# A change to a kernel

A Trainium2 kernel in raw Bass. Each change is traced through the code before it is run; then its result is given, and at the end why.

## The inputs

From the reference program:

~~~python
D_MODEL = 1024
BATCH = 1
SEQ = 2048
DEPTH = 1
GRID_W = 64
CTX_LEN = 256
RET_HEAD_DIM = 128
RET_WIDTH = D_MODEL // 2
RET_HEADS = RET_WIDTH // RET_HEAD_DIM
RET_CHUNK = 128
RET_EPS = 1e-5
ROPE_BASE = 10000.0
RWKV_HEAD_DIM = 64
RWKV_WIDTH = D_MODEL // 2
RWKV_HEADS = RWKV_WIDTH // RWKV_HEAD_DIM
DECAY_LORA = 64
ICLR_LORA = 64
GATE_LORA = 128
RWKV_EPS = 64e-5
N_EXPERTS = 16
EXPERT_FF = 1024
CAPACITY_FACTOR = 2
N_MOD = 6
NORM_EPS = 1e-6
STATE_SIZES = (RET_WIDTH, RET_WIDTH, RWKV_WIDTH, RWKV_WIDTH, DECAY_LORA, ICLR_LORA)
QUERY_SIZES = (RET_WIDTH, RET_WIDTH, RWKV_WIDTH, GATE_LORA, 2 * D_MODEL)
STATE_COLS = sum(STATE_SIZES)
IN_COLS = STATE_COLS + sum(QUERY_SIZES)
SHIFT_STATE_COLS = 2 * RWKV_WIDTH + DECAY_LORA + ICLR_LORA
SHIFT_QUERY_COLS = RWKV_WIDTH + GATE_LORA
SHIFT_COLS = SHIFT_STATE_COLS + SHIFT_QUERY_COLS
kernel_name = 'hybrid_retention_rwkv7_ecmoe_dit_layer'
_drawn_inputs = setup_inputs
def setup_inputs(seed: int = 0) -> dict:
    key = jax.random.key(seed)
    ks = iter(jax.random.split(key, 32))
    f32 = jnp.float32
    def nrm(shape, scale):
        return scale * jax.random.normal(next(ks), shape, f32)
    L, D = DEPTH, D_MODEL
    ret_init = jnp.log(-jnp.log1p(-(2.0 ** (-5.0 - jnp.arange(RET_HEADS, dtype=f32)))))
    return {
        'x': nrm((BATCH, SEQ, D), 1.0),
        'c': nrm((BATCH, D), 1.0),
        'ctx': nrm((BATCH, CTX_LEN, D), 1.0),
        'c_ctx': nrm((D,), 1.0),
        'w_mod': nrm((L, D, N_MOD * D), 0.5 * D ** -0.5),
        'b_mod': nrm((L, N_MOD * D), 0.02),
        'norm_g': 1.0 + nrm((L, 4, D), 0.05),
        'w_in': nrm((L, D, IN_COLS), D ** -0.5),
        'ret_log_decay': ret_init[None, None, :] + nrm((L, 2, RET_HEADS), 0.1),
        'ret_gn_g': 1.0 + nrm((L, RET_WIDTH), 0.05),
        'rwkv_mu': jax.random.uniform(next(ks), (L, 2, SHIFT_COLS), f32, 0.0, 0.5),
        'rwkv_k_k': 0.85 + nrm((L, RWKV_WIDTH), 0.05),
        'rwkv_k_a': 1.0 + nrm((L, RWKV_WIDTH), 0.05),
        'rwkv_r_k': nrm((L, RWKV_WIDTH), 0.1),
        'rwkv_w0': jax.random.uniform(next(ks), (L, 2, RWKV_WIDTH), f32, -6.0, 0.0),
        'rwkv_w2': nrm((L, 2, DECAY_LORA, RWKV_WIDTH), 0.5 * DECAY_LORA ** -0.5),
        'rwkv_a0': nrm((L, 2, RWKV_WIDTH), 0.1),
        'rwkv_a2': nrm((L, 2, ICLR_LORA, RWKV_WIDTH), ICLR_LORA ** -0.5),
        'rwkv_g2': nrm((L, GATE_LORA, RWKV_WIDTH), GATE_LORA ** -0.5),
        'rwkv_ln_g': 1.0 + nrm((L, RWKV_WIDTH), 0.05),
        'rwkv_ln_b': nrm((L, RWKV_WIDTH), 0.02),
        'w_br_ret': nrm((L, RET_WIDTH, D), RET_WIDTH ** -0.5),
        'w_br_rwkv': nrm((L, RWKV_WIDTH, D), RWKV_WIDTH ** -0.5),
        'w_out': nrm((L, D, D), D ** -0.5),
        'w_router': nrm((L, D, N_EXPERTS), D ** -0.5),
        'w_gate': nrm((L, N_EXPERTS, D, EXPERT_FF), D ** -0.5),
        'w_up': nrm((L, N_EXPERTS, D, EXPERT_FF), D ** -0.5),
        'w_down': nrm((L, N_EXPERTS, EXPERT_FF, D), EXPERT_FF ** -0.5),
    }
def setup_inputs(seed=0):
    import zlib
    import numpy as np
    out = dict(_drawn_inputs(seed))
    spreads = {}
    factors = {'rwkv_ln_b': 7.867, 'rwkv_a0': 3.592, 'rwkv_w2': 2.667}
    for name, (base, spread) in spreads.items():
        noise = np.random.default_rng([zlib.crc32(name.encode()), seed]).standard_normal(out[name].shape)
        drawn = base * np.exp(spread * noise) if base else spread * noise
        out[name] = jnp.asarray(drawn.astype(out[name].dtype))
    for name, factor in factors.items():
        out[name] = (out[name] * factor).astype(out[name].dtype)
    return out
~~~

## The kernel

This version passes the check below. Parts that the changes do not touch are left out, as marked.

~~~python
from contextlib import ExitStack
import numpy as np
import concourse.bass as bass
from concourse import mybir
F32 = mybir.dt.float32
F32R = mybir.dt.float32r
BF16 = mybir.dt.bfloat16
I32 = mybir.dt.int32
U32 = mybir.dt.uint32
ALU = mybir.AluOpType
ACT = mybir.ActivationFunctionType
AX = mybir.AxisListType
P = 128
D = 1024
KT = D // P
CTX, LAT = 256, 2048
# ... lines 17 to 19 left out
RH, RD = 4, 128
WH, WD = 8, 64
HALF = 512
NE, CAP, FF = 16, 256, 1024
# ... lines 24 to 27 left out
ds = bass.ds
Z_RK, Z_RV, Z_K, Z_V, Z_WA, Z_GD, Z_RQ, Z_R, Z_RG, Z_MG = 0, 4, 8, 12, 16, 17, 18, 22, 26, 30
NZ = 46
START = 1
class Room:
# ... lines 33 to 38 left out
        done = self.stack.__exit__(*a)
# ... lines 40 to 43 left out
    def sb(self, name, shape, dt=F32):
        return self.stack.enter_context(self.nc.sbuf_tensor(f"{self.tag}__{name}", list(shape), dt))
    def ps(self, name, shape, dt=F32):
        return self.stack.enter_context(self.nc.psum_tensor(f"{self.tag}__{name}", list(shape), dt))
    def sem(self, name, start=None):
        self.sems.append((self.nc.alloc_semaphore(f"{self.tag}__{name}"), self.start if start is None else start))
        return self.sems[-1][0]
    def block(self):
        for sem, start in self.sems:
# ... lines 53 to 57 left out
class Steps:
    def __init__(self, eng, sem, base=0):
        self.eng, self.sem, self.base, self.n = eng, sem, base, 0
    def done(self, ins):
        self.n += 1
        return ins.then_inc(self.sem, 1)
    def wait(self):
        self.eng.wait_ge(self.sem, self.base + self.n + START)
# ... lines 66 to 70 left out
def modulation(nc, T):
    NB, W = MOD // 512, 512
# ... lines 73 to 124 left out
        ident = room.sb("ident", [P, P])
# ... lines 126 to 139 left out
            const_in, ready = r1.sem("const_in"), r1.sem("ready")
# ... lines 141 to 299 left out
def rwkv_channels(nc, T):
    W = TOK + 1
    SEGS = [(0, CTX, 0), (CTX + 1, W, CTX)]
    with Room(nc, "rch", start=0) as room:
        sb, sem = room.sb, room.sem
        ones = sb("ones", [P, P])
# ... lines 306 to 310 left out
        X = [sb(f"X{u}", [P, W + 2]) for u in range(3)]
# ... lines 312 to 319 left out
        const_in, zeroed, keep_ok = sem("const_in"), sem("zeroed"), sem("keep_ok")
        x_in = [sem(f"x_in{u}") for u in range(3)]
        scaled, half, shifted = sem("scaled"), sem("half"), sem("shifted")
        squared, summed, rooted, ks_ok, kka_ok, recip, kkn_ok = [sem(n) for n in (
            "squared", "summed", "rooted", "ks_ok", "kka_ok", "recip", "kkn_ok")]
# ... lines 325 to 486 left out
def rwkv_chunks(nc, T):
# ... lines 488 to 490 left out
    with Room(nc, "rwc") as room:
        sb, sem = room.sb, room.sem
        ident = sb("ident", [P, P])
# ... lines 494 to 506 left out
        sg, L, D, D2, e_bk, e_rho, e_al, av, kd, bb, bon = [sb(n, [P, 4, C]) for n in (
            "sg", "L", "D", "D2", "e_bk", "e_rho", "e_al", "av", "kd", "bb", "bon")]
# ... lines 509 to 515 left out
        H = [sb(f"H{d}", [P, 4, WD]) for d in range(2)]
# ... lines 517 to 521 left out
        XB, TP, TTP = [[room.ps(f"{n}{g}", [P, 512]) for g in range(NG)] for n in ("XB", "TP", "TTP")]
# ... lines 523 to 525 left out
        const_in, const_ok, spent = sem("const_in"), sem("const_ok"), sem("spent")
# ... lines 527 to 532 left out
        S = {n: sem(n) for n in N}
# ... lines 534 to 642 left out
        def _(act):
# ... lines 644 to 674 left out
            def starts(d, at, ahead):
# ... lines 676 to 678 left out
                def turned(j):
# ... lines 680 to 752 left out
        def _(ve):
# ... lines 754 to 824 left out
            def body(i, d, at):
                e = 1 - d
                def state():
# ... lines 828 to 830 left out
                    for o in range(2):
                        r = slice(64 * o, 64 * o + 64)
                        ins = tt(H[e][r, :, :], TP[0][r, 0:256].rearrange("p (q c) -> p q c", q=4), hb[r, :, o, :], ALU.add)
# ... lines 834 to 869 left out
        def _(pe):
# ... lines 871 to 885 left out
            def pairs(q, d, at, ahead):
# ... lines 887 to 925 left out
            def inverse_seed(at):
                pe.wait_ge(S["hadd"], at("hadd") + START)
                pe.wait_ge(S["t32"], at("t32") + START)
                for g in range(NG):
# ... lines 930 to 933 left out
                    mm(TTP[g][:, :], identb[:, :], TTb[:, g, :, :].rearrange("p h c -> p (h c)"), start=True, stop=False,
                       skip_group_check=True).then_inc(S["t0m"], 1)
# ... lines 936 to 952 left out
            def right_side(e, at):
# ... lines 954 to 956 left out
                for q in range(4):
                    mm(f4(PB[0])[:, q, :], AR[e][:, q, 0, :], Hb[e][:, q, :, :].rearrange("p o c -> p (o c)"), start=(q == 0), stop=False,
                       skip_group_check=True)
                for n in range(WH):
                    m = mm(PB[0][:, WD * n:WD * n + WD], BK[e][:, n, 2, :], v_t[e][:, WD * n:WD * n + WD], start=False, stop=True,
                           skip_group_check=True)
# ... lines 963 to 981 left out
            def outputs1(e, at):
                pe.wait_ge(S["rhc"], at("rhc", 1) + START)
                for q in range(4):
                    mm(f4(PB[0])[:, q, :], Hb[e][:, q, :, :].rearrange("p o c -> p (o c)"), AR[e][:, q, 1, :], start=(q == 0), stop=False,
                       skip_group_check=True)
                for n in range(WH):
                    r = slice(64 * (n % 2), 64 * (n % 2) + 64)
                    m = mm(f4(PB[0])[r, n // 2, :], v_t[e][:, WD * n:WD * n + WD], BK[e][:, n, 3, :], start=False, stop=False,
                           skip_group_check=True)
# ... lines 991 to 996 left out
            def outputs2(e, at):
                pe.wait_ge(S["uc"], at("uc", 1) + START)
                for n in range(WH):
                    r = slice(64 * (n % 2), 64 * (n % 2) + 64)
                    m = mm(f4(PB[0])[r, n // 2, :], U[:, WD * n:WD * n + WD], BK[e][:, n, 1, :], start=False, stop=True,
                           skip_group_check=True)
                m.then_inc(S["ym"], 1)
            def state(e, at):
                pe.wait_ge(S["t32"], at("t32", 1) + START)
                for key, val in ((kappa_t, v_t[e]), (beta_t, U)):
                    for n in range(WH):
                        r, c = slice(64 * (n % 2), 64 * (n % 2) + 64), slice(WD * (n // 2), WD * (n // 2) + WD)
                        at_n = slice(WD * n, WD * n + WD)
                        m = mm(TP[0][r, c], key[e][:, at_n], val[:, at_n], start=(key is kappa_t and n < 2), stop=key is beta_t,
                               skip_group_check=True)
# ... lines 1012 to 1049 left out
def rotate(nc, T):
    with Room(nc, "rot") as room:
        sb, sem = room.sb, room.sem
# ... lines 1053 to 1057 left out
        const_in, fa, fb, fo, zero = sem("const_in"), sem("fa"), sem("fb"), sem("fo"), sem("zero")
# ... lines 1059 to 1076 left out
        def _(ve):
            ve.wait_ge(const_in, 32 + START)
            for j, (name, row, q, s, lo) in enumerate(JOBS):
                x1, x2 = x[j % 2]
# ... lines 1081 to 1092 left out
        def _(act):
            for j, (name, row, q, s, lo) in enumerate(JOBS):
# ... lines 1095 to 1097 left out
                for h in range(2):
                    if name == "kTr":
                        ins = act.activation(o[j % 2][h][:, 0:CTX], x[j % 2][h][:, 0:CTX], ACT.Copy, scale=s)
                    else:
                        ins = act.activation(o[j % 2][h][:, 0:CTX], cos[:, 0:CTX], ACT.Copy, scale=0.0)
# ... lines 1103 to 1119 left out
def retention_backward(nc, T):
    C = P
    with Room(nc, "rtb") as room:
        sb, sem = room.sb, room.sem
        ident = sb("ident", [P, P])
# ... lines 1125 to 1128 left out
        spent, const_in, setup, zeroed = sem("spent"), sem("const_in"), sem("setup"), sem("zeroed")
# ... lines 1130 to 1208 left out
def retention_forward(nc, T):
    C = P
    with Room(nc, "rtf") as room:
        sb, sem = room.sb, room.sem
        ident = sb("ident", [P, P])
# ... lines 1214 to 1222 left out
        kp, vp, s_p, o_p, rp, tp = [room.ps(n, [P, RH, C]) for n in ("kp", "vp", "s_p", "o_p", "rp", "tp")]
        spent, stats, const_in, setup, table, ready = sem("spent"), sem("stats"), sem("const_in"), sem("setup"), sem("table"), sem("ready")
# ... lines 1225 to 1316 left out
        def _(ve):
# ... lines 1318 to 1328 left out
            def body(u, f, s):
# ... lines 1330 to 1358 left out
                for h in range(RH):
                    ins = ve.tensor_scalar(on[:, h, :], o_p[:, h, :], mv[:, h, 0:1], rs[:, h:h + 1], ALU.subtract, ALU.mult)
                ins.then_inc(on_ok, 1)
            def gate(u, f):
                ve.wait_ge(o_turned, f + 1 + START)
                ve.wait_ge(y_out[u], (f - u) * 8 + START)
                for h in range(RH):
                    ins = ve.scalar_tensor_tensor(yr[u][:, h, :], tp[:, h, :], gn[:, h:h + 1], gT[u][:, h, :], ALU.mult, ALU.mult)
# ... lines 1367 to 1414 left out
def rwkv_output(nc, T):
    NL, B = LAT // P, 4
    with Room(nc, "rwo") as room:
        sb, sem = room.sb, room.sem
        ident, ln, eps = sb("ident", [P, P]), sb("ln", [P, 2, 4]), sb("eps", [P, 1])
# ... lines 1420 to 1432 left out
         wg_ok, w_ok) = [sem(n) for n in ("const_in", "spent", "be_ok", "ys_ok", "bn", "stats", "aggr", "rooted", "rec",
                                          "yc_ok", "yn_ok", "y_turned", "b_turned", "wn_ok", "wb_ok", "wg_ok", "w_ok")]
# ... lines 1435 to 1508 left out
        def _(act):
            act.wait_ge(const_in, 48 + START)
            with act.Fori(0, NL // B) as i:
                for u in range(B):
# ... lines 1513 to 1518 left out
                    for q in range(4):
                        ins = act.activation(wn[:, q, :], yp[u % 2][:, q, :], ACT.Identity, scale=ln[:, 0, q:q + 1], bias=ln[:, 1, q:q + 1])
# ... lines 1521 to 1542 left out
def branch_products(nc, T):
    W, NB, NM = 512, LAT // 512, KT
    with Room(nc, "brp") as room:
        sb, sem = room.sb, room.sem
# ... lines 1547 to 1621 left out
        def _(ve):
# ... lines 1623 to 1629 left out
            def gates(n, i):
# ... lines 1631 to 1669 left out
def mixer_output(nc, T):
    NL = LAT // P
    with Room(nc, "mxo") as room:
        sb, sem = room.sb, room.sem
# ... lines 1674 to 1676 left out
        m, x, yg, x1, xh = [[sb(f"{n}{u}", [P, KT, P] if n == "m" else [P, D]) for u in range(2)] for n in ("m", "x", "yg", "x1", "xh")]
# ... lines 1678 to 1682 left out
        (const_in, gg_ok, w_hi, w_lo, m_hi, m_lo, made, sums, rooted, rec, sums2, rooted2, rec2, yg_ok, x1_ok, xh_ok, spent) = [sem(n) for n in (
            "const_in", "gg_ok", "w_hi", "w_lo", "m_hi", "m_lo", "made", "sums", "rooted", "rec", "sums2", "rooted2", "rec2", "yg_ok",
            "x1_ok", "xh_ok", "spent")]
# ... lines 1686 to 1728 left out
        def pairs(eng, body):
# ... lines 1730 to 1813 left out
def router(nc, T):
    NL = LAT // P
    with Room(nc, "rou") as room:
        sb, sem = room.sb, room.sem
        ident, wr = sb("ident", [P, P]), sb("wr", [P, KT, NE])
# ... lines 1819 to 1821 left out
        affT = sb("affT", [NE, LAT])
        tp = [room.ps(f"tp{u}", [P, KT, P]) for u in range(2)]
        lg, ap = [[room.ps(f"{n}{u}", s) for u in range(2)] for n, s in (("lg", [P, NE]), ("ap", [NE, P]))]
        x_in = [sem(f"x_in{u}") for u in range(2)]
        (const_in, spent, turned, h_ok, h_rest, made, mx_ok, ex_ok, den_ok, af_ok, a_turned, a_ok, out) = [sem(n) for n in (
            "const_in", "spent", "turned", "h_ok", "h_rest", "made", "mx_ok", "ex_ok", "den_ok", "af_ok", "a_turned", "a_ok", "out")]
        block = room.block()
        @block.sync
        def _(sp):
            sp.dma_start(ident[:, :], T["ident"]).then_inc(const_in, 16)
            sp.dma_start(wr[:, :, :], T["w_router"][0].rearrange("(k p) e -> p k e", p=P)).then_inc(const_in, 16)
            for u in range(2):
                sp.dma_start(x[u][:, :], T["xh"][u * P:(u + 1) * P, :]).then_inc(x_in[u], 16)
            with sp.Fori(0, NL // 2 - 1) as i:
                for u in range(2):
                    at = sp.snap(i * (2 * P) + (2 + u) * P)
                    sp.wait_ge(turned, sp.snap(i * 2 + (u + 1) + START))
                    sp.sem_inc(spent, 1)
                    sp.dma_start(x[u][:, :], T["xh"][ds(at, P), :]).then_inc(x_in[u], 16)
            sp.wait_ge(a_ok, NL + START)
            sp.dma_start(T["affT"], affT[:, :]).then_inc(out, 16)
            sp.wait_ge(out, 16 + START)
        def ahead(eng, move, soft):
            move(0, 0)
            with eng.Fori(0, NL // 2 - 1) as i:
# ... lines 1847 to 1853 left out
        def _(pe):
            pe.wait_ge(const_in, 16 * 2 + START)
            def turn(u, n):
                pe.wait_ge(x_in[u], (n - u) * 8 + 16 + START)
                if not isinstance(n, int):
                    for moved in (h_ok, h_rest):
                        pe.wait_ge(moved, n - 1 + START)
                for k in range(KT):
                    t = pe.transpose(tp[u][:, k, :], x[u][:, k * P:(k + 1) * P], ident[:, :])
                t.then_inc(turned, 1)
# ... lines 1864 to 1872 left out
            def back(u, i, n):
                pe.wait_ge(af_ok, n + 1 + START)
                pe.wait_ge(a_ok, i * 2 + START)
                pe.transpose(ap[u][:, :], af[u][:, :], ident[:, :]).then_inc(a_turned, 1)
            with pe.Fori(0, NL // 2 - 1) as i:
# ... lines 1878 to 1886 left out
        def _(act):
            def move(u, n):
                act.wait_ge(turned, n + 1 + START)
                act.wait_ge(made, max(n - 1, 0) + START if isinstance(n, int) else n - 1 + START)
                act.activation(h[u][:, 0:KT // 2, :], tp[u][:, 0:KT // 2, :], ACT.Copy).then_inc(h_ok, 1)
            def soft(u, n):
                act.wait_ge(mx_ok, n + 1 + START)
                act.wait_ge(af_ok, n + START)
                act.activation(ex[u][:, :], lg[u][:, :], ACT.Exp, bias=mx[:, :], accum_out=den[:, :]).then_inc(ex_ok, 1)
                act.wait_ge(a_turned, n + 1 + START)
                act.activation(affT[:, ds(n * P, P)], ap[u][:, :], ACT.Copy).then_inc(a_ok, 1)
            ahead(act, move, soft)
        @block.vector
        def _(ve):
            def move(u, n):
                ve.wait_ge(turned, n + 1 + START)
                ve.wait_ge(made, max(n - 1, 0) + START if isinstance(n, int) else n - 1 + START)
                ve.tensor_copy(h[u][:, KT // 2:KT, :], tp[u][:, KT // 2:KT, :]).then_inc(h_rest, 1)
            def soft(u, n):
                ve.wait_ge(made, n + 1 + START)
                ve.wait_ge(ex_ok, n + START)
                ve.tensor_reduce(mx[:, :], lg[u][:, :], AX.X, ALU.max, negate=True).then_inc(mx_ok, 1)
                ve.wait_ge(ex_ok, n + 1 + START)
                ve.reciprocal(rden[:, :], den[:, :]).then_inc(den_ok, 1)
                ve.wait_ge(den_ok, n + 1 + START)
                ve.wait_ge(a_turned, max(n - 1, 0) + START if isinstance(n, int) else n - u + START)
                ve.tensor_scalar(af[u][:, :], ex[u][:, :], rden[:, 0:1], None, ALU.mult).then_inc(af_ok, 1)
# ... lines 1914 to 2064 stand in the diff
    ZEROED = 8 * (LAT // P)
    with Room(nc, "exp") as room:
        sb, sem = room.sb, room.sem
        ident, zero = sb("ident", [P, P]), sb("zero", [P, D])
        slots, gates = sb("slots", [P, NE, 2], I32), sb("gates", [P, NE, 2])
        raw = [sb(f"raw{s}", [P, KT, W]) for s in range(2)]
        wh, wl = [[sb(f"{n}{s}", [P, KT, W], F32R) for s in range(2)] for n in ("wh", "wl")]
        xg = [sb(f"xg{t}", [P, D]) for t in range(2)]
        xh, xl = sb("xh", [P, KT, CAP], F32R), sb("xl", [P, KT, CAP], F32R)
        sg, hv = sb("sg", [P, 2, W]), sb("hv", [P, 2, W])
        hh, hl = sb("hh", [P, 8, CAP], F32R), sb("hl", [P, 8, CAP], F32R)
        rows = [[sb(f"rows{u}{t}", [P, D]) for t in range(2)] for u in range(2)]
        offs = [[sb(f"offs{u}{t}", [P, 1], I32) for t in range(2)] for u in range(2)]
        gsc = [sb(f"gsc{u}", [P, 2]) for u in range(2)]
        acc = [room.ps(f"acc{a}", [P, 2, W]) for a in range(3)]
        tp = room.ps("tp", [P, KT, P])
        w_in = [sem(f"w_in{s}") for s in range(2)]
        x_in, added = [[sem(f"{n}{s}", start=0) for s in range(2)] for n in ("x_in", "added")]
        (const_in, zero_ok, w_hi, w_lo, made, turned, x_hi, x_lo, silu_ok, hid_ok, h_turned, h_hi, h_lo, rows_ok,
         lists_ok, spent, spent_v) = [sem(n) for n in ("const_in", "zero_ok", "w_hi", "w_lo", "made", "turned",
                                              "x_hi", "x_lo", "silu_ok", "hid_ok", "h_turned", "h_hi", "h_lo", "rows_ok", "lists_ok", "spent", "spent_v")]
        wx = T["w_x"]
        moe = T["moe"]
        hid_t = tp[:, :, :].rearrange("p (m t) c -> p m (t c)", t=2)
        block = room.block()
        def experts_of(eng, body):
            with eng.Fori(0, NE // 2) as i:
                for u in range(2):
                    body(u, i, i * 2 + u)
# ... lines 2094 to 2101 stand in the diff
                for s in range(2):
                    chunk = sp.snap((i * 2 + (2 + s)) % ALL)
                    sp.wait_ge(w_lo, sp.snap(i * 2 + (s + 1) + START))
                    sp.sem_inc(spent, 1)
                    sp.dma_start(raw[s][:, :, :], wx[ds(chunk, 1)]).then_inc(w_in[s], 16)
            for s in range(2):
                sp.wait_ge(w_in[s], 16 * (ALL // 2 + 1) + START)
        @block.gpsimd
        def _(gp):
            gp.memset(zero[:, :], 0.0).then_inc(zero_ok, 1)
            gp.wait_ge(zero_ok, 1 + START)
            def gather(u):
                for t in range(2):
                    gp.indirect_dma_start(xg[t][:, :], None, T["xh"], bass.IndirectOffsetOnAxis(offs[u][t][:, 0:1], 0)).then_inc(x_in[t], 16)
            gp.wait_ge(lists_ok, 4 + START)
            gather(0)
            for n in range(LAT // P):
                gp.dma_start(moe[n * P:(n + 1) * P, :], zero[:, :]).then_inc(added[n % 2], 16)
            for u in range(2):
                gp.wait_ge(added[u], ZEROED)
            def body(u, i, n):
                gp.wait_ge(turned, n * 2 + 2 + START)
                gp.sem_inc(spent, 1)
                gp.wait_ge(lists_ok, n * 4 + 8 + START)
                gp.sem_inc(spent, 1)
                gather(1 - u)
                gp.wait_ge(rows_ok, n * 2 + 3 + START)
                gp.sem_inc(spent, 1)
                gp.wait_ge(added[1 - u], i * 32 + 32 * u + ZEROED)
                gp.sem_inc(spent, 1)
                for t in range(2):
                    gp.indirect_dma_start(moe, bass.IndirectOffsetOnAxis(offs[u][t][:, 0:1], 0), rows[u][t][:, :], None,
                                          compute_op=ALU.add).then_inc(added[u], 16)
            experts_of(gp, body)
            for u in range(2):
                gp.wait_ge(added[u], 16 * NE + ZEROED)
            for t in range(2):
                gp.wait_ge(x_in[t], 16 * (NE + 1))
        @block.tensor
        def _(pe):
            def turn(t, n):
                pe.wait_ge(x_in[t], n * 16 + 16)
                pe.wait_ge(x_lo, n * 2 + t + START)
                for k in range(KT):
                    m = pe.transpose(tp[:, k, :], xg[t][:, k * P:(k + 1) * P], ident[:, :])
                m.then_inc(turned, 1)
            def turn_hidden(h, n):
                pe.wait_ge(hid_ok, n * 2 + (h + 1) + START)
                pe.wait_ge(h_lo, n * 2 + h + START)
                for m in range(4):
                    for t in range(2):
                        last = pe.transpose(tp[:, 2 * m + t, :], hv[:, t, m * P:(m + 1) * P], ident[:, :])
                last.then_inc(h_turned, 1)
# ... lines 2155 to 2162 left out
            def body(u, i, n):
                pe.wait_ge(x_lo, n * 2 + 2 + START)
                free = [(hid_ok, n * 2), (rows_ok, n * 2), (rows_ok, n * 2 + 1), (silu_ok, n * 2 + 1), (hid_ok, n * 2 + 1), (silu_ok, n * 2 + 2)]
                for j in range(NC):
# ... lines 2167 to 2169 left out
                    if j < 4:
                        for t in range(2):
                            mm = token_rows(a, s, t, 0, 8, xh, xl)
# ... lines 2173 to 2191 left out
        def _(act):
            def move(t, n):
                act.wait_ge(turned, n * 2 + (t + 1) + START)
                act.activation(xh[:, :, t * P:(t + 1) * P], tp[:, :, :], ACT.Copy).then_inc(x_hi, 1)
# ... lines 2196 to 2205 left out
            def body(u, i, n):
                for j in range(NC):
# ... lines 2208 to 2224 left out
                    else:
                        half = j - 4
                        act.wait_ge(added[u], i * 32 + ZEROED)
                        for t in range(2):
                            ins = act.activation(rows[u][t][:, half * W:(half + 1) * W], acc[j % 3][:, t, :], ACT.Copy, scale=gsc[u][:, t:t + 1])
# ... lines 2230 to 2232 left out
        def _(ve):
            def lists(v, n):
# ... lines 2235 to 2275 left out
def output(nc, T):
    NL, B, W = LAT // (2 * P), 4, 2
    with Room(nc, "out") as room:
        sb, sem = room.sb, room.sem
# ... lines 2280 to 2284 left out
        const_in, gg_ok, sums, rooted, rec, mn_ok, o_ok, spent = [sem(n) for n in ("const_in", "gg_ok", "sums", "rooted", "rec", "mn_ok", "o_ok", "spent")]
        block = room.block()
        pairs = lambda t, at: t[ds(at, W * P), :].rearrange("(p s) d -> p s d", s=W)
        @block.sync
        def _(sp):
            def load(u, at):
                sp.dma_start(m[u][:, :, :], pairs(T["moe"], at)).then_inc(rows_in[u], 16)
                sp.dma_start(x[u][:, :, :], pairs(T["x1"], at)).then_inc(rows_in[u], 16)
            load(0, 0)
            sp.dma_start(g2[:, :], T["mod_rows"][0:1, 5 * D:6 * D].to_broadcast([P, D])).then_inc(const_in, 16)
            sp.dma_start(ng[:, :], T["norm_g"][0, 3:4, :].to_broadcast([P, D])).then_inc(const_in, 16)
            for u in range(1, B):
                load(u, u * W * P)
            with sp.Fori(0, NL // B - 1) as i:
                for u in range(B):
# ... lines 2300 to 2302 left out
                    sp.sem_inc(spent, 1)
                    sp.dma_start(pairs(T["out"], here), o[u][:, :, :]).then_inc(out[u], 16)
                    load(u, at)
            for u in range(B):
                sp.wait_ge(o_ok, (NL - B + 1 + u) * W + START)
                sp.dma_start(pairs(T["out"], LAT + (u - B) * W * P), o[u][:, :, :]).then_inc(out[u], 16)
# ... lines 2309 to 2311 left out
        def _(act):
            act.wait_ge(gg_ok, 1 + START)
            with act.Fori(0, NL // B) as i:
                for u in range(B):
                    act.wait_ge(rows_in[u], i * 32 + 32 + START)
                    act.wait_ge(sums, i * (B * W) + u * W + START)
                    for s in range(W):
                        act.activation(sq[s][:, :], m[u][:, s, :], ACT.Square, accum_out=ss[u][:, s:s + 1]).then_inc(sums, 1)
# ... lines 2320 to 2323 left out
        def _(ve):
# ... lines 2325 to 2328 left out
            with ve.Fori(0, NL // B) as i:
                for u in range(B):
# ... lines 2331 to 2338 left out
                    for s in range(W):
                        ve.wait_ge(mn_ok, n * W + (s + 1) + START)
                        ve.tensor_tensor(o[u][:, s, :], mn[s][:, :], x[u][:, s, :], ALU.add).then_inc(o_ok, 1)
def shape_constants():
    f = np.float32
    out = {"ident": np.eye(P, dtype=f)}
    t = np.arange(LAT)
    inv = 10000.0 ** (-np.arange(32, dtype=f) / 32)
    ang = np.concatenate([(t // 64)[:, None] * inv, (t % 64)[:, None] * inv], -1).astype(f)
    out["cosT"] = np.tile(np.cos(ang).T, (2, 1)).astype(f)
    out["sinT"] = np.tile(np.sin(ang).T, (2, 1)).astype(f)
    s, u = np.arange(P)[:, None], np.arange(P)[None, :]
    quad, level, first = np.zeros((P, 2, 4, P), f), np.zeros((P, 2, 6, P), f), np.zeros((P, 2, P), f)
# ... lines 2352 to 2363 left out
    out["head_ones"] = np.kron(np.eye(2), np.ones((64, 64))).astype(f)
    out["head_ones2"] = np.repeat(np.eye(2, dtype=f), 64, 0)
    out["ident2"] = np.tile(np.eye(64, dtype=f), (2, 1))
    scanm = np.ones((P, 4, P), f)
    scanm[:, :, 0] = 0
    out["scanm"] = scanm
    out["tail_pos"] = np.stack([P - 1 - np.arange(P), np.arange(P)], 1).astype(f)
    rel = np.zeros((P, 6, P), f)
    rel[:, 0], rel[:, 1] = np.maximum(u - s, 0), np.maximum(s - u, 0)
    rel[:, 2], rel[:, 3] = u >= s, s >= u
    rel[:, 4], rel[:, 5] = u + 1, P - u
    out["rel"] = rel
# ... lines 2376 to 2382 stand in the diff
    out["token_ids"] = ids
    return out
INPUTS = ("c", "c_ctx", "b_mod", "norm_g", "ret_log_decay", "ret_gn_g", "rwkv_mu", "rwkv_k_k", "rwkv_k_a", "rwkv_r_k", "rwkv_w0",
          "rwkv_w2", "rwkv_a0", "rwkv_a2", "rwkv_g2", "rwkv_ln_g", "rwkv_ln_b", "w_br_ret", "w_br_rwkv", "w_out", "w_router")
# ... lines 2387 to 2393 stand in the diff
    return np.concatenate([pairs, np.arange(HALF, q0), q0 + 3 * HALF + np.arange(P), q0 + pairs, q0 + 2 * HALF + np.arange(HALF),
                           q0 + HALF + np.arange(HALF), q0 + 3 * HALF + P + np.arange(2 * D)])
def layout(a):
    out = {n: a[n] for n in INPUTS}
    out["w_mod"] = a["w_mod"][0].reshape(KT, P, MOD // 512, 512).transpose(2, 1, 0, 3)
    out["tokens"] = np.concatenate([a["ctx"][0], a["x"][0]])
    w = a["w_in"][0][:, columns()].reshape(KT, P, NZ, P).transpose(2, 1, 0, 3)
    out["w_z"] = np.concatenate([w, np.zeros((2, P, KT, P), w.dtype)])
    g, u, d = [a[n][0].reshape(NE, 8, P, 2, 512).transpose(0, 3, 2, 1, 4) for n in ("w_gate", "w_up", "w_down")]
    out["w_x"] = np.stack([g[:, 0], u[:, 0], g[:, 1], u[:, 1], d[:, 0], d[:, 1]], 1).reshape(NE * 6, P, 8, 512)
    out.update(shape_constants())
    return {n: np.ascontiguousarray(v) for n, v in out.items()}
STAGES = (modulation, projection, rwkv_channels, rwkv_chunks, rotate, retention_backward, retention_forward, rwkv_output,
          branch_products, mixer_output, router, choose, experts, output)
def build(nc, arrays):
    T = {n: nc.dram_tensor(f"in_{n}", list(v.shape), I32 if v.dtype == np.int32 else F32, kind="ExternalInput").ap()
# ... lines 2410 to 2416 stand in the diff
def kernel(**inputs):
    import concourse.bacc as bacc
    from concourse.bass_utils import run_bass_kernel_spmd
    arrays = layout({n: np.asarray(v) for n, v in inputs.items()})
    nc = bacc.Bacc("TRN2", target_bir_lowering=False, num_devices=1)
    build(nc, arrays)
    nc.finalize()
    res = run_bass_kernel_spmd(nc, [{f"in_{n}": v for n, v in arrays.items()}], core_ids=[0])
    return res.results[0]["out"].reshape(1, LAT, D)
~~~

## The check

Each version is built for the chip and then run in the instruction-level simulator with its race detector on. The run must end, and the outputs must be finite and agree with the reference within bounds. A version can fail by a data race, a semaphore race, a deadlock, NaN or inf, wrong values, a read of memory that it has not written, or a refusal by the build. The simulator fills memory that was never written with NaN and refuses most reads of bytes that still belong to an earlier tile.

## Change 1, to the kernel above

~~~diff
--- before.py
+++ after.py
@@ -1914,151 +1914,180 @@
             ahead(ve, move, soft)
 def choose(nc, T):
     SEG = LAT // 8
-    NBITS = 30
-    CH = LAT // P
+    ROUNDS = 15
+    HI, LO, NF = 32, 8, 5
+    MAGIC = 1.5 * 2.0 ** 23
     with Room(nc, "cho") as room:
         sb, sem = room.sb, room.sem
         A = sb("A", [P, SEG])
-        bits = sb("bits", [P, NBITS], I32)
+        bits = sb("bits", [P, ROUNDS, 3], I32)
         ident, same, before = sb("ident", [P, P]), sb("same", [P, P]), sb("before", [P, P])
         iota, ids = sb("iota", [P, CAP]), sb("ids", [P, 2, P, 2])
-        iota16 = sb("iota16", [P, CAP], BF16)
+        iota16 = sb("iota16", [P, HI], BF16)
         ge = sb("ge", [P, SEG])
-        t, cand = sb("t", [P, 1], I32), sb("cand", [P, 1], I32)
-        cnt, kept = sb("cnt", [P, 1]), sb("kept", [P, 1])
+        work = [sb(f"work{u}", [P, 4]) for u in range(2)]
+        t, cand = sb("t", [P, 1]), sb("cand", [P, 3], I32)
+        cnt = sb("cnt", [P, 4])
         gt, eq, pre, ok, pick, sel, run, posm = [sb(n, [P, SEG]) for n in ("gt", "eq", "pre", "ok", "pick", "sel", "run", "posm")]
         ones = sb("ones", [P, SEG])
-        cg, ce, cs, need, thr, base = [sb(n, [P, 1]) for n in ("cg", "ce", "cs", "need", "thr", "base")]
-        posT, affT = sb("posT", [P, 2, P]), sb("affT", [P, 2, P])
+        need, thr, base = [sb(n, [P, 1]) for n in ("need", "thr", "base")]
+        affT = sb("affT", [P, 2, P])
         rest = [sb(f"rest{j}", [P, 2, P]) for j in range(2)]
-        info = sb("info", [P, 2, P, 5], BF16)
-        hot = [sb(f"hot{u}", [P, CH, CAP], BF16) for u in range(2)]
-        slots, gates = sb("slots", [P, NE, 2], I32), sb("gates", [P, NE, 2])
-        tot = room.ps("tot", [P, 4])
-        tp = room.ps("tp", [P, 2, 2, P])
-        res = [room.ps(f"res{u}", [P, 2, 8]) for u in range(2)]
-        const_in, out = sem("const_in"), sem("out")
-        (cand_ok, ge_ok, cnt_ok, tot_ok, kept_ok, t_ok, step, summed, turned, moved, hot_ok, found, read, info_ok) = [sem(n) for n in (
-            "cand_ok", "ge_ok", "cnt_ok", "tot_ok", "kept_ok", "t_ok", "step", "summed", "turned", "moved", "hot_ok", "found",
-            "read", "info_ok")]
-        f32 = lambda a: a[:, :].bitcast(F32)
-        listed = sem("listed")
-        parts, two = sb("parts", [P, NE, 2, 5]), sb("two", [P, NE, 2])
+        info = sb("info", [P, NF, 2, P], BF16)
+        shift, big, hi = [sb(n, [P, 2, P]) for n in ("shift", "big", "hi")]
+        hib, lob = sb("hib", [P, 2, P], BF16), sb("lob", [P, 2, P], BF16)
+        hot_hi = sb("hot_hi", [P, 2, P, HI], BF16)
+        hot_lo = sb("hot_lo", [P, 2, P, LO], BF16)
+        told = sb("told", [P, 2, P, NF, LO], BF16)
+        parts, two = sb("parts", [P, 4, NF, LO]), sb("two", [P, 4, LO])
+        slots, gates = sb("slots", [P, 4, LO], I32), sb("gates", [P, 4, LO])
+        tot = room.ps("tot", [P, 8])
+        tp, posT = room.ps("tp", [P, 2, P]), room.ps("posT", [P, 2, P])
+        res = room.ps("res", [P, 4, NF, LO])
+        const_in, a_in, out = sem("const_in"), sem("a_in"), sem("out")
+        (cand_ok, cnt_ok, tot_ok, kept_ok, t_ok, step, prep, summed, a_turned, turned, hot_ok, told_ok, found, listed) = [sem(n) for n in (
+            "cand_ok", "cnt_ok", "tot_ok", "kept_ok", "t_ok", "step", "prep", "summed", "a_turned", "turned", "hot_ok", "told_ok", "found", "listed")]
+        f32 = lambda a: a.bitcast(F32)
         block = room.block()
         @block.sync
         def _(sp):
-            for dst, name in ((ident, "ident"), (same, "same_expert"), (before, "segments_before"), (iota, "iota"), (bits, "bits")):
+            sp.dma_start(A[:, :], T["affT"].rearrange("e (s c) -> (e s) c", s=8)).then_inc(a_in, 16)
+            sp.dma_start(bits[:, :, :], T["bits"]).then_inc(a_in, 16)
+            for dst, name in ((same, "same_expert"), (ident, "ident"), (before, "segments_before"), (iota, "iota")):
                 sp.dma_start(dst[:, :], T[name]).then_inc(const_in, 16)
             sp.dma_start(ids[:, :, :, :], T["token_ids"]).then_inc(const_in, 16)
-            sp.dma_start(A[:, :], T["affT"].rearrange("e (s c) -> (e s) c", s=8)).then_inc(const_in, 16)
-            sp.wait_ge(listed, 1 + START)
-            sp.dma_start(T["slots"], slots[:, :, :]).then_inc(out, 16)
-            sp.dma_start(T["gates"], gates[:, :, :]).then_inc(out, 16)
+            sp.wait_ge(listed, 2 + START)
+            sp.dma_start(T["slots"].rearrange("e (a l) -> (e a) l", l=LO).rearrange("(g p) l -> p g l", p=P), slots[:, :, :]).then_inc(out, 16)
+            sp.dma_start(T["gates"].rearrange("e (a l) -> (e a) l", l=LO).rearrange("(g p) l -> p g l", p=P), gates[:, :, :]).then_inc(out, 16)
             sp.wait_ge(out, 32 + START)
         @block.vector
         def _(ve):
-            st = Steps(ve, step)
-            ve.wait_ge(const_in, 16 * 7 + START)
-            ve.memset(t[:, :], 0)
-            st.done(ve.memset(ones[:, :], 1.0))
+            st, pr = Steps(ve, step), Steps(ve, prep)
+            ve.memset(ones[:, :], 1.0)
+            st.done(ve.memset(work[0][:, :], 0.0))
+            ve.wait_ge(a_in, 32 + START)
             st.wait()
-            with ve.Fori(0, NBITS) as i:
-                ve.wait_ge(t_ok, i + START)
-                ve.tensor_tensor(cand[:, :], t[:, :], bits[:, ds(i, 1)], ALU.bitwise_or).then_inc(cand_ok, 1)
+            def prepare(i):
+                if i == 0:
+                    ve.wait_ge(const_in, 80 + START)
+                    pr.done(ve.tensor_copy(iota16[:, :], iota[:, 0:HI]))
+                if i == 1:
+                    pr.done(ve.tensor_copy(info[:, 0, :, :], ids[:, :, :, 0]))
+                if i == 2:
+                    pr.done(ve.tensor_copy(info[:, 1, :, :], ids[:, :, :, 1]))
+                if i == 3:
+                    ve.wait_ge(a_turned, 1 + START)
+                    pr.done(ve.tensor_copy(affT[:, :, :], tp[:, :, :]))
+                src = (affT, rest[0], rest[1])
+                if i in (4, 6, 8):
+                    pr.wait()
+                    pr.done(ve.tensor_copy(info[:, 2 + (i - 4) // 2, :, :], src[(i - 4) // 2][:, :, :]))
+                if i in (5, 7):
+                    pr.wait()
+                    j = (i - 5) // 2
+                    pr.done(ve.tensor_tensor(rest[j][:, :, :], src[j][:, :, :], info[:, 2 + j, :, :], ALU.subtract))
+            for i in range(ROUNDS):
+                u = i % 2
+                now = work[u][:, 0:1]
+                if i:
+                    ve.wait_ge(t_ok, i + START)
+                ve.tensor_tensor(cand[:, :], now.bitcast(I32).to_broadcast([P, 3]), bits[:, i, :], ALU.bitwise_or).then_inc(cand_ok, 1)
                 ve.wait_ge(cand_ok, i + 1 + START)
-                ve.tensor_scalar(ge[:, :], A[:, :], f32(cand), None, ALU.is_ge).then_inc(ge_ok, 1)
-                ve.wait_ge(ge_ok, i + 1 + START)
-                ve.wait_ge(tot_ok, i + START)
-                ve.tensor_reduce(cnt[:, :], ge[:, :], AX.X, ALU.add).then_inc(cnt_ok, 1)
+                if i:
+                    ve.wait_ge(tot_ok, i + START)
+                for j in range(3):
+                    last = ve.tensor_scalar(ge[:, :], A[:, :], f32(cand[:, j:j + 1]), 0.0, ALU.is_ge, ALU.add, accum_out=cnt[:, j:j + 1])
+                last.then_inc(cnt_ok, 1)
+                prepare(i)
                 ve.wait_ge(tot_ok, i + 1 + START)
-                ve.scalar_tensor_tensor(kept[:, :], tot[:, 0:1], float(CAP), f32(cand), ALU.is_ge, ALU.mult).then_inc(kept_ok, 1)
+                ve.scalar_tensor_tensor(work[u][:, 1:4], tot[:, 0:3], float(CAP), f32(cand[:, :]), ALU.is_ge, ALU.mult).then_inc(kept_ok, 1)
                 ve.wait_ge(kept_ok, i + 1 + START)
-                ve.tensor_tensor(f32(t), f32(t), kept[:, :], ALU.max).then_inc(t_ok, 1)
-            ve.wait_ge(t_ok, NBITS + START)
-            st.done(ve.tensor_scalar(gt[:, :], A[:, :], f32(t), None, ALU.is_gt))
-            st.done(ve.tensor_scalar(eq[:, :], A[:, :], f32(t), None, ALU.is_equal))
+                to = work[1 - u][:, 0:1] if i < ROUNDS - 1 else t[:, :]
+                ve.tensor_reduce(to, work[u][:, :], AX.X, ALU.max).then_inc(t_ok, 1)
+            ve.wait_ge(t_ok, ROUNDS + START)
+            ve.wait_ge(tot_ok, ROUNDS + START)
+            ve.tensor_scalar(gt[:, :], A[:, :], t[:, 0:1], 0.0, ALU.is_gt, ALU.add, accum_out=cnt[:, 0:1]).then_inc(summed, 1)
+            ve.tensor_scalar(eq[:, :], A[:, :], t[:, 0:1], 0.0, ALU.is_equal, ALU.add, accum_out=cnt[:, 1:2]).then_inc(summed, 1)
+            ve.wait_ge(summed, 2 + START)
+            st.done(ve.tensor_tensor_scan(pre[:, :], ones[:, :], eq[:, :], 0.0, ALU.mult, ALU.add))
+            ve.wait_ge(tot_ok, ROUNDS + 1 + START)
+            st.done(ve.tensor_scalar(need[:, :], tot[:, 4:5], -1.0, float(CAP), ALU.mult, ALU.add))
             st.wait()
-            ve.tensor_reduce(cg[:, :], gt[:, :], AX.X, ALU.add).then_inc(summed, 1)
-            ve.tensor_reduce(ce[:, :], eq[:, :], AX.X, ALU.add).then_inc(summed, 1)
-            st.done(ve.tensor_tensor_scan(pre[:, :], ones[:, :], eq[:, :], 0.0, ALU.mult, ALU.add))
-            ve.wait_ge(tot_ok, NBITS + 1 + START)
-            st.done(ve.tensor_scalar(need[:, :], tot[:, 1:2], -1.0, float(CAP), ALU.mult, ALU.add))
+            st.done(ve.tensor_tensor(thr[:, :], need[:, :], tot[:, 5:6], ALU.subtract))
             st.wait()
-            st.done(ve.tensor_tensor(thr[:, :], need[:, :], tot[:, 2:3], ALU.subtract))
-            st.wait()
-            st.done(ve.tensor_scalar(ok[:, :], pre[:, :], thr[:, 0:1], None, ALU.is_le))
-            st.wait()
-            st.done(ve.tensor_tensor(pick[:, :], ok[:, :], eq[:, :], ALU.mult))
+            st.done(ve.scalar_tensor_tensor(pick[:, :], pre[:, :], thr[:, 0:1], eq[:, :], ALU.is_le, ALU.mult))
             st.wait()
             st.done(ve.tensor_tensor(sel[:, :], pick[:, :], gt[:, :], ALU.add))
             st.wait()
-            ve.tensor_reduce(cs[:, :], sel[:, :], AX.X, ALU.add).then_inc(summed, 1)
+            ve.tensor_reduce(cnt[:, 2:3], sel[:, :], AX.X, ALU.add).then_inc(summed, 1)
             st.done(ve.tensor_tensor_scan(run[:, :], ones[:, :], sel[:, :], 0.0, ALU.mult, ALU.add))
-            ve.wait_ge(tot_ok, NBITS + 2 + START)
-            st.done(ve.tensor_copy(base[:, :], tot[:, 3:4]))
+            ve.wait_ge(tot_ok, ROUNDS + 2 + START)
+            st.done(ve.tensor_copy(base[:, :], tot[:, 6:7]))
             st.wait()
             st.done(ve.scalar_tensor_tensor(ok[:, :], run[:, :], base[:, 0:1], sel[:, :], ALU.add, ALU.mult))
             st.wait()
             ve.tensor_scalar(posm[:, :], ok[:, :], 1.0, None, ALU.subtract).then_inc(summed, 1)
             ve.wait_ge(turned, 1 + START)
-            ve.tensor_copy(posT[:, :, :], tp[:, 0, :, :]).then_inc(moved, 1)
-            ve.tensor_copy(affT[:, :, :], tp[:, 1, :, :]).then_inc(moved, 1)
-            st.done(ve.tensor_copy(iota16[:, :], iota[:, :]))
-            ve.tensor_copy(info[:, :, :, 0:2], ids[:, :, :, :]).then_inc(info_ok, 1)
-            ve.wait_ge(moved, 2 + START)
-            for j, src in enumerate((affT, rest[0], rest[1])):
-                st.done(ve.tensor_copy(info[:, :, :, 2 + j], src[:, :, :]))
+            st.done(ve.tensor_scalar(shift[:, :, :], posT[:, :, :], 1.0 / LO, -0.4375, ALU.mult, ALU.add))
+            st.wait()
+            st.done(ve.tensor_scalar(big[:, :, :], shift[:, :, :], MAGIC, None, ALU.add))
+            st.wait()
+            st.done(ve.tensor_scalar(hi[:, :, :], big[:, :, :], MAGIC, None, ALU.subtract))
+            st.wait()
+            st.done(ve.tensor_copy(hib[:, :, :], hi[:, :, :]))
+            st.done(ve.scalar_tensor_tensor(lob[:, :, :], hi[:, :, :], -float(LO), posT[:, :, :], ALU.mult, ALU.add))
+            st.wait()
+            pr.wait()
+            for h in range(2):
+                st.done(ve.tensor_tensor(hot_lo[:, h, :, :], lob[:, h, :, None].to_broadcast([P, P, LO]),
+                                         iota16[:, None, 0:LO].to_broadcast([P, P, LO]), ALU.is_equal))
                 st.wait()
-                if j < 2:
-                    st.done(ve.tensor_tensor(rest[j][:, :, :], src[:, :, :], info[:, :, :, 2 + j], ALU.subtract))
-                    st.wait()
-            ve.sem_inc(info_ok, 1)
-            def mark(u, i, n):
-                ve.wait_ge(found, i * 2 + START)
-                for c in range(CH):
-                    ins = ve.tensor_scalar(hot[u][:, c, :], iota16[:, :], posT[:, c % 2, ds(n * 8 + c // 2, 1)], None, ALU.is_equal)
-                ins.then_inc(hot_ok, 1)
-            with ve.Fori(0, NE // 2) as i:
-                for u in range(2):
-                    n = i * 2 + u
-                    mark(u, i, n)
-                    ve.wait_ge(found, n + 1 + START)
-                    ve.tensor_copy(parts[:, ds(n, 1), :, :], res[u][:, None, :, 0:5]).then_inc(read, 1)
-            ve.wait_ge(read, NE + START)
-            st.done(ve.scalar_tensor_tensor(slots[:, :, :], parts[:, :, :, 0], float(P), parts[:, :, :, 1], ALU.mult, ALU.add))
-            st.done(ve.tensor_tensor(two[:, :, :], parts[:, :, :, 2], parts[:, :, :, 3], ALU.add))
+                for j in range(NF):
+                    ve.tensor_tensor(told[:, h, :, j, :], hot_lo[:, h, :, :], info[:, j, h, :, None].to_broadcast([P, P, LO]),
+                                     ALU.mult).then_inc(told_ok, 1)
+                ve.tensor_tensor(hot_hi[:, h, :, :], hib[:, h, :, None].to_broadcast([P, P, HI]),
+                                 iota16[:, None, :].to_broadcast([P, P, HI]), ALU.is_equal).then_inc(hot_ok, 1)
+            ve.wait_ge(found, 1 + START)
+            st.done(ve.tensor_copy(parts[:, :, :, :], res[:, :, :, :]))
             st.wait()
-            st.done(ve.tensor_tensor(gates[:, :, :], two[:, :, :], parts[:, :, :, 4], ALU.add))
+            ve.scalar_tensor_tensor(slots[:, :, :], parts[:, :, 0, :], float(P), parts[:, :, 1, :], ALU.mult, ALU.add).then_inc(listed, 1)
+            st.done(ve.tensor_tensor(two[:, :, :], parts[:, :, 2, :], parts[:, :, 3, :], ALU.add))
             st.wait()
-            ve.sem_inc(listed, 1)
+            ve.tensor_tensor(gates[:, :, :], two[:, :, :], parts[:, :, 4, :], ALU.add).then_inc(listed, 1)
         @block.tensor
         def _(pe):
-            pe.wait_ge(const_in, 16 * 7 + START)
-            with pe.Fori(0, NBITS) as i:
+            pe.wait_ge(const_in, 80 + START)
+            pe.wait_ge(a_in, 32 + START)
+            for h in range(2):
+                m = pe.transpose(tp[:, h, :], A[:, h * P:(h + 1) * P], ident[:, :])
+            m.then_inc(a_turned, 1)
+            for i in range(ROUNDS):
                 pe.wait_ge(cnt_ok, i + 1 + START)
-                pe.wait_ge(kept_ok, i + START)
-                pe.matmul(tot[:, 0:1], same[:, :], cnt[:, :], start=True, stop=True).then_inc(tot_ok, 1)
+                if i:
+                    pe.wait_ge(kept_ok, i + START)
+                pe.matmul(tot[:, 0:3], same[:, :], cnt[:, 0:3], start=True, stop=True).then_inc(tot_ok, 1)
             pe.wait_ge(summed, 2 + START)
-            pe.matmul(tot[:, 1:2], same[:, :], cg[:, :], start=True, stop=True)
-            pe.matmul(tot[:, 2:3], before[:, :], ce[:, :], start=True, stop=True).then_inc(tot_ok, 1)
+            pe.wait_ge(kept_ok, ROUNDS + START)
+            pe.matmul(tot[:, 4:5], same[:, :], cnt[:, 0:1], start=True, stop=True)
+            pe.matmul(tot[:, 5:6], before[:, :], cnt[:, 1:2], start=True, stop=True).then_inc(tot_ok, 1)
             pe.wait_ge(summed, 3 + START)
-            pe.matmul(tot[:, 3:4], before[:, :], cs[:, :], start=True, stop=True).then_inc(tot_ok, 1)
+            pe.matmul(tot[:, 6:7], before[:, :], cnt[:, 2:3], start=True, stop=True).then_inc(tot_ok, 1)
             pe.wait_ge(summed, 4 + START)
             for h in range(2):
-                pe.transpose(tp[:, 0, h, :], posm[:, h * P:(h + 1) * P], ident[:, :])
-                m = pe.transpose(tp[:, 1, h, :], A[:, h * P:(h + 1) * P], ident[:, :])
+                m = pe.transpose(posT[:, h, :], posm[:, h * P:(h + 1) * P], ident[:, :])
             m.then_inc(turned, 1)
-            pe.wait_ge(info_ok, 2 + START)
-            with pe.Fori(0, NE // 2) as i:
-                for u in range(2):
-                    n = i * 2 + u
-                    pe.wait_ge(hot_ok, n + 1 + START)
-                    pe.wait_ge(read, i * 2 + START)
-                    for h in range(2):
-                        for c in range(CH):
-                            m = pe.matmul(res[u][:, h, 0:5], hot[u][:, c, h * P:(h + 1) * P], info[:, c % 2, ds(n * 8 + c // 2, 1), :],
-                                          start=(c == 0), stop=(c == CH - 1))
-                    m.then_inc(found, 1)
+            for g in range(4):
+                for h in range(2):
+                    if g == 0:
+                        pe.wait_ge(told_ok, NF * (h + 1) + START)
+                        pe.wait_ge(hot_ok, h + 1 + START)
+                    for s in range(8):
+                        for q in range(4):
+                            c = (4 * g + q) * 8 + s
+                            m = pe.matmul(res[32 * q:32 * q + 32, g, :, :].rearrange("p f l -> p (f l)"), hot_hi[:, h, c, :],
+                                          told[:, h, c, :, :].rearrange("p f l -> p (f l)"), start=(h == 0 and s == 0), stop=(h == 1 and s == 7),
+                                          skip_group_check=True)
+            m.then_inc(found, 1)
 def experts(nc, T):
     NC, W = 6, 512
     ALL = NE * NC
@@ -2094,8 +2123,9 @@
         @block.sync
         def _(sp):
             sp.dma_start(ident[:, :], T["ident"]).then_inc(const_in, 16)
-            sp.dma_start(slots[:, :, :], T["slots"]).then_inc(const_in, 16)
-            sp.dma_start(gates[:, :, :], T["gates"]).then_inc(const_in, 16)
+            with nc.allow_non_contiguous_dma("token lists, pairs of slots over partitions"):
+                sp.dma_start(slots[:, :, :], T["slots"].rearrange("e (p t) -> p e t", t=2)).then_inc(const_in, 16)
+                sp.dma_start(gates[:, :, :], T["gates"].rearrange("e (p t) -> p e t", t=2)).then_inc(const_in, 16)
             for s in range(2):
                 sp.dma_start(raw[s][:, :, :], wx[s]).then_inc(w_in[s], 16)
             with sp.Fori(0, ALL // 2) as i:
@@ -2376,7 +2406,7 @@
     out["same_expert"] = (s // 8 == u // 8).astype(f)
     out["segments_before"] = ((s // 8 == u // 8) & (s < u)).astype(f)
     out["iota"] = np.tile(np.arange(CAP, dtype=f), (P, 1))
-    out["bits"] = np.tile(1 << np.arange(29, -1, -1, dtype=np.int32), (P, 1))
+    out["bits"] = np.tile(np.arange(1, 4, dtype=np.int32)[None, :] << np.arange(28, -1, -2, dtype=np.int32)[:, None], (P, 1, 1))
     ids = np.zeros((P, 2, P, 2), f)
     ids[..., 0] = (np.arange(P) % 8 * 2)[None, None, :] + np.arange(2)[None, :, None]
     ids[..., 1] = np.arange(P)[:, None, None]
@@ -2387,7 +2417,7 @@
 SCRATCH = {"mod_rows": [2, MOD], "zT": [NZ * P, TOK], "kS": [HALF, TOK], "kkn": [HALF, TOK], "kka": [HALF, TOK], "vS": [HALF, TOK],
            "rS": [HALF, TOK], "rrk": [HALF, TOK], "gT": [HALF, LAT], "waS": [P, TOK], "y": [2, HALF, TOK], "bonus": [2, TOK, WH],
            "kTr": [HALF, TOK], "qTr": [HALF, TOK], "Rb": [NT, P, RH, P], "yrT": [HALF, LAT], "ywT": [HALF, LAT], "mixT": [D, LAT],
-           "x1": [LAT, D], "xh": [LAT, D], "affT": [NE, LAT], "gates": [P, NE, 2], "moe": [LAT, D]}
+           "x1": [LAT, D], "xh": [LAT, D], "affT": [NE, LAT], "gates": [NE, CAP], "moe": [LAT, D]}
 def columns():
     q0 = 4 * HALF + P
     pairs = np.arange(HALF).reshape(2, 2, 2, 64).transpose(0, 2, 1, 3).reshape(-1)
@@ -2410,7 +2440,7 @@
          for n, v in arrays.items()}
     for n, shape in SCRATCH.items():
         T[n] = nc.dram_tensor(f"s_{n}", shape, F32).ap()
-    T["slots"] = nc.dram_tensor("s_slots", [P, NE, 2], I32).ap()
+    T["slots"] = nc.dram_tensor("s_slots", [NE, CAP], I32).ap()
     T["out"] = nc.dram_tensor("out", [LAT, D], F32, kind="ExternalOutput").ap()
     for stage in STAGES:
         stage(nc, T)
~~~

### Trace

1. Hunks in order.
 - `choose`, buffers: `bits` becomes [P,15,3]. `work`, `cand` [P,3] and `cnt` [P,4] are new or reshaped. `info` is [P,5,2,P] bf16; `hot_hi`, `hot_lo`, `told`, `shift`, `big`, `hi`, `hib` and `lob` are new. PSUM holds `tot`, `tp`, `posT`, `res`. Semaphores `a_in`, `prep`, `a_turned`, `told_ok` are added; `ge_ok`, `moved`, `read`, `info_ok` go.
 - `choose`, sync queue: `affT` and `bits` count on `a_in`, five constants on `const_in`; results leave in another layout.
 - `choose`, vector: an unrolled 15-round search, `prepare`, fused counts, hi/lo one-hots.
 - `choose`, tensor: early transpose of `A`, three-column counts, 32-row matmuls into `res`.
 - `experts`: slot and gate loads use `"e (p t) -> p e t"`.
 - Host: new `bits`; scratch `gates` and `slots` become [NE,CAP].

2. Do the bits cover the old search? Shifts run 28, 26, ..., 0, which is 15 values, times 1, 2, 3. Round 0 tries 1<<28, 2<<28 and 3<<28, so bits 29 and 28; round 7 has shift 14; round 14 tries 1, 2, 3. The tile shape is (P,15,3). The expert total does not increase with the candidate, so the maximum of `work[u]` (the old threshold, and each candidate or 0) is the largest accepted value. This matches 30 single-bit rounds.

3. Search hand-offs. Round 0 reads `work[0][:,0:1]`, zeroed before `st.wait()`. The OR signals `cand_ok`=1 above START, and the counts follow that wait. The third count signals `cnt_ok`; PE writes `tot[:,0:3]` and signals `tot_ok`. `kept_ok` precedes the reduce into `work[1][:,0:1]`. Round 1 waits `t_ok` 1. At round 7, PE waits `cnt_ok` 8 and `kept_ok` 7, so `tot` is not overwritten under its reader. Round 14 has u=0 and writes `t`, and the code then waits `t_ok` 15. `work[1][:,1:4]` is written before its first reduce, so nothing unwritten is read. `cnt` is rewritten only after `tot_ok` i.

4. Three `tensor_scalar` calls in a round write the whole of `ge`, with no wait between them. Does that expose a race? Nothing reads `ge`, and the counts go to separate columns of `cnt`. The calls share one strict-FIFO engine, with equal shapes and the same output pattern. The Trainium skill's vector page reports stale same-engine reads without a semaphore; it does not say that two writes swap. The passing `output` stage uses two `sq` buffers and waits on `sums` before reusing them, which may be caution or a detector's demand. This remains open as the main risk. The third count's signal follows the earlier two in queue order, and DVE completes in that order, so `cnt` itself is covered.

5. Constants. `a_in` gets two DMAs, 32; `const_in` gets same, ident, before, iota and ids, 80. Vector waits 32 before `bits` and `A`, and 80 in `prepare(0)` before `iota` and `ids`. PE waits both before `transpose(tp...)`. No partial count serves as a signal.

6. `prepare`. Trip 3 waits `a_turned` and copies `affT`; trip 4 rounds it to field 2; trip 5 makes `rest[0]`; trip 6 field 3; trip 7 `rest[1]`; trip 8 field 4. Every dependent trip begins with `pr.wait()`. Could its `tp` read hit PE's `tot` matmul in one bank? At trip 3 both may run at once. The router's `tp`, `lg` and `ap` fill eight banks if every tensor takes whole banks, and old `choose` alternated small `res` tensors between PE and DVE. With whole banks `tot`, `tp`, `posT` and `res` use four.

7. Tie handling. `gt` and `eq` counts go to `cnt` columns 0 and 1 after `tot_ok` 15. PE waits `summed` 2 and `kept_ok` 15, then writes `tot` columns 4 and 5. Vector waits `tot_ok` 16, forms `need`, waits, and forms `thr`. The fused `pick` is (pre ≤ thr)·eq, as before. The selected sum signals `summed` 3, PE writes column 6, and `tot_ok` 17 releases `base`. `posm` signals `summed` 4 and `turned` releases `posT`. Every number matches.

8. Positions. For pos=8a+b the shifted value lies within a±0.4375, so adding and subtracting 1.5·2²³ gives a; no half-way case exists. Position 0 gives hi 0, lo 0; 255 gives 31.4375, so hi 31, lo 7. Position −1 gives −0.5625, so hi −1, lo 7; no entry of `iota16` is −1, so `hot_hi` is zero there. The bf16 values are exact. `posT` is the sole PSUM input of each operation, and all SBUF inputs start at partition 0.

9. One-hots. For each h, `hot_lo` is waited for, five products signal `told_ok`, then `hot_hi` signals `hot_ok`. PE waits 5 and 1, then 10 and 2, during g=0; later g need nothing more. `pr.wait()` covers `iota16` and `info`. Broadcast shapes are [P,128,8] and [P,128,32], with output step 40 in `told`, legal for SBUF.

10. `res` accumulation. For g=0, h=0, s=0, q=0..3 each starts its own quadrant, which the skill's PSUM page keeps independent even in one bank. Subsequent s and h accumulate. g=1 clears the bits again, but g=0 is finished and its data survives. Last: g=3, h=1, s=7, q=3 gives c=127. All 128 partitions and 640 bytes are written. Is output partition 96 legal? The tensor page names column tiles at 0/32/64/96, and M is 32. N=40 fits; both operands are bf16.

11. Readout. `found` follows the last in-order matmul. Row p=32q+hi at g is expert 4g+q, position 8hi+l. The store row g·128+p equals (4g+q)·32+hi, the right [NE,CAP] row. `slots` and the last gate sum each signal `listed`, and the DMA waits for 2. Ids are (2·segment+h)·128+p, which fits (0..15)·P+(0..127). Three bf16 parts rebuild the gate.

12. `experts` receives slots 2p+t at [p,e,t], formerly t·128+p. Gates take the same permutation, and gather, scaling and scatter use the same list, so the sum per token is unchanged. The destination shape stays [P,16,2], and `const_in` still gets three DMAs. Eight-byte runs stand inside the permission block.

13. Space: `told` 20480, `hot_hi` 16384 and `hot_lo` 4096 bytes dominate a total near 70 KiB, far below the limit.

14. Weighing. No arithmetic, count or layout fault was found. The riskiest new access is the repeated write of `ge`, closed only by DVE queue order and the absence of a reader; a strict detector would report it as B in round 0. The riskiest cross-engine access, PE reading `told` and `hot_hi`, is closed by `pe.wait_ge(told_ok, NF * (h + 1) + START)` and the `hot_ok` wait after it. The forecast is a pass.

Verdict before the run: it passes the check (chance of passing: 70 in 100).

### Result

The version failed with a data race.

~~~text
RaceCondition: Single-core race (core 0)
WRITE(cho__ge) without proper synchronization with prior op WRITE(cho__ge) which is DVE instruction #3097, but this WRITE is only synchronized with DVE instructions through #3096.
Prior Instruction I-8936 : DVE TensorScalarPtr wait:S[cho__cand_ok]>=2 out=[dt.float32@cho__ge_set:[[256, 128], [1, 256]], dt.float32@cho__cnt_set:[[4, 128], [1, 1]]] in=[dt.float32@cho__A_set:[[256, 128], [1, 256]], dt.float32@cho__cand_set:[[3, 128], [1, 1]], 0] op0=AluOpType.is_ge reverse0=False op1=AluOpType.add reverse1=False apply_transpose=False is_tensor_scalar_addr=False is_scalar_tensor_tensor=False is_tensor_tensor_scan=False negate_second_output=False 
Current Instruction I-8937 : DVE TensorScalarPtr out=[dt.float32@cho__ge_set:[[256, 128], [1, 256]], dt.float32@cho__cnt_set+1:[[4, 128], [1, 1]]] in=[dt.float32@cho__A_set:[[256, 128], [1, 256]], dt.float32@cho__cand_set+1:[[3, 128], [1, 1]], 0] op0=AluOpType.is_ge reverse0=False op1=AluOpType.add reverse1=False apply_transpose=False is_tensor_scalar_addr=False is_scalar_tensor_tensor=False is_tensor_tensor_scan=False negate_second_output=False 
~~~

## Trying a fix

Steps 4 and 14 named this risk. DVE #3097 is I-8936, j=0 (`cand_ok`>=2: round 0); I-8937, j=1, rewrites `cho__ge` synchronized only through #3096. Each count needs its own `ge` plane; `tot_ok` orders their reuse next round. No like slip is printed elsewhere.

~~~diff
--- before.py
+++ after.py
@@ -1925,5 +1925,5 @@
         iota, ids = sb("iota", [P, CAP]), sb("ids", [P, 2, P, 2])
         iota16 = sb("iota16", [P, HI], BF16)
-        ge = sb("ge", [P, SEG])
+        ge = sb("ge", [P, 3, SEG])
         work = [sb(f"work{u}", [P, 4]) for u in range(2)]
         t, cand = sb("t", [P, 1]), sb("cand", [P, 3], I32)
@@ -1997,5 +1997,5 @@
                     ve.wait_ge(tot_ok, i + START)
                 for j in range(3):
-                    last = ve.tensor_scalar(ge[:, :], A[:, :], f32(cand[:, j:j + 1]), 0.0, ALU.is_ge, ALU.add, accum_out=cnt[:, j:j + 1])
+                    last = ve.tensor_scalar(ge[:, j, :], A[:, :], f32(cand[:, j:j + 1]), 0.0, ALU.is_ge, ALU.add, accum_out=cnt[:, j:j + 1])
                 last.then_inc(cnt_ok, 1)
                 prepare(i)
~~~

The three counts of a round now write disjoint planes. Before the next round reuses them, the third count's `cnt_ok` reaches PE and `tot_ok` returns to DVE, covering all three in queue order. No semaphore count changes, and `ge` grows by 2048 bytes per partition, small beside step 13's total. The run stopped in round 0, so a fault in the one-hots or 32-row matmuls could still be hidden; a pass is more likely. Chance of passing: 82 in 100.

The patched version passed the check.

The pass confirms that overlapping writes of `ge` were what stopped the first run, and that no other fault stops the check; the patched version was not run on a chip. The patch cures the fault: three planes remove the overlap without an added wait or a lost part of the change. It gives up 2048 bytes per partition. A wait between the counts was another place to mend, at the cost of more order. By the code, the results on a chip are the same with and without the patch; what it removes is the overlap that the race detector refuses.

## Why change 1 failed

The deciding rule comes from the message: under the race detector, two writes of the same bytes on DVE need a wait or an explicit drain, and DVE queue order does not count as either.

On a chip the fault does no harm, by the code: `ge` is never read, so the order in which its bytes land cannot change a result, and the counts go to separate columns. The old kernel wrote `ge` once per round and waited on `ge_ok` and `tot_ok` before the next write.

The trace in hindsight. Step 4 found the right pair of writes and asked the right question, then left it "open as the main risk"; step 14 called it "closed only by DVE queue order and the absence of a reader" and forecast a pass. The forecast rested on an unchecked assumption: that the detector accepts queue order or ignores buffers without a reader.

The printed code pointed the other way. `output` gives its throwaway squares two buffers, `sq[s]`, and waits on `sums` before writing them again, although the printed lines show no reader of `sq`. The removed `choose` code also had waits between successive writes of `ge`, but there a reduce read `ge`, so it is weaker evidence. Step 4 cited the first and left it undecided between "caution or a detector's demand".

Step 14's "closed" was false for the race detector. Its naming of round 0, in case of a strict detector, was correct and should have been the verdict. The recounted space total of the failing version is about 66 KiB per partition, a little under the "near 70 KiB" of step 13.

To carry over. When an edit unrolls an instruction into several per round, check every output for overlap, including an elementwise output kept only for its accumulator. In raw code under this race detector, two overlapping writes on DVE need a wait or an explicit drain between them, or separate buffers or planes, even if nothing reads the bytes. The rule does not carry over to every engine: the matmuls that accumulate into `res` on PE write the same bytes with no wait between them, and they passed.
